# A change to a kernel

A Trainium2 kernel in raw Bass. Each change is traced through the code before it is run; then its result is given, and at the end why.

## The inputs

From the reference program:

~~~python
D_MODEL = 1024
BATCH = 1
SEQ = 1024
DEPTH = 2
CHUNK = 64
BRANCH_WIDTH = D_MODEL // 2
N_BRANCHES = 4
HEAD_DIM = 64
N_Q_HEADS = BRANCH_WIDTH // HEAD_DIM
N_KV_HEADS = 2
Q_PER_KV = N_Q_HEADS // N_KV_HEADS
KV_WIDTH = N_KV_HEADS * HEAD_DIM
WINDOW = 128
WINDOW_CHUNKS = WINDOW // CHUNK
ROPE_THETA = 10000.0
POOL_WINDOWS = (2, 4, 8, 16)
N_POOL_GROUPS = len(POOL_WINDOWS)
POOL_GROUP = BRANCH_WIDTH // N_POOL_GROUPS
SGU_CHUNK = 128
N_SGU_GROUPS = 4
SGU_GROUP = BRANCH_WIDTH // N_SGU_GROUPS
CONV_WIDTH = 31
EPS = 1e-6
_SIZES = (
    BRANCH_WIDTH, KV_WIDTH, KV_WIDTH, BRANCH_WIDTH,
    BRANCH_WIDTH, BRANCH_WIDTH,
    BRANCH_WIDTH, BRANCH_WIDTH, BRANCH_WIDTH,
    BRANCH_WIDTH, BRANCH_WIDTH, BRANCH_WIDTH,
    N_BRANCHES * D_MODEL,
)
IN_WIDTH = int(sum(_SIZES))
SPLIT_POINTS = tuple(int(v) for v in np.cumsum(_SIZES)[:-1])
kernel_name = "hybrid_parallel_gated_streaming_block"
_drawn_inputs = setup_inputs
def setup_inputs(seed: int = 0) -> dict:
    key = jax.random.key(seed)
    ks = jax.random.split(key, 20)
    f32 = jnp.float32
    nrm = lambda k, shape, s: jax.random.normal(k, shape, f32) * s
    L, W = DEPTH, BRANCH_WIDTH
    return {
        "x": nrm(ks[0], (BATCH, SEQ, D_MODEL), 1.0),
        "norm_g": 1.0 + nrm(ks[1], (L, D_MODEL), 0.05),
        "w_in": nrm(ks[2], (L, D_MODEL, IN_WIDTH), D_MODEL ** -0.5),
        "q_norm_g": 1.0 + nrm(ks[3], (L, HEAD_DIM), 0.05),
        "k_norm_g": 1.0 + nrm(ks[4], (L, HEAD_DIM), 0.05),
        "attn_sinks": nrm(ks[5], (L, N_Q_HEADS), 0.5),
        "pool_mix": nrm(ks[6], (L, N_POOL_GROUPS, POOL_GROUP, POOL_GROUP), POOL_GROUP ** -0.5),
        "pool_scale": 1.0 + nrm(ks[7], (L, W), 0.1),
        "sgu_ln_g": 1.0 + nrm(ks[8], (L, W), 0.05),
        "sgu_ln_b": nrm(ks[9], (L, W), 0.02),
        "sgu_w": nrm(ks[10], (L, N_SGU_GROUPS, SGU_CHUNK, SGU_CHUNK), SGU_CHUNK ** -0.5),
        "sgu_b": 1.0 + nrm(ks[11], (L, N_SGU_GROUPS, SGU_CHUNK), 0.1),
        "conv_w": nrm(ks[12], (L, CONV_WIDTH, W), CONV_WIDTH ** -0.5),
        "conv_b": nrm(ks[13], (L, W), 0.02),
        "conv_ln_g": 1.0 + nrm(ks[14], (L, W), 0.05),
        "conv_ln_b": nrm(ks[15], (L, W), 0.02),
        "w_branch": nrm(ks[16], (L, N_BRANCHES, W, D_MODEL), W ** -0.5),
        "w_out": nrm(ks[17], (L, D_MODEL, D_MODEL), D_MODEL ** -0.5),
    }
def setup_inputs(seed=0):
    import zlib
    import numpy as np
    out = dict(_drawn_inputs(seed))
    spreads = {}
    factors = {'q_norm_g': 8.0,
     'k_norm_g': 8.0,
     'attn_sinks': 8.0,
     'sgu_ln_g': 3.358,
     'sgu_ln_b': 7.84,
     'conv_b': 5.627,
     'conv_ln_g': 3.896,
     'conv_ln_b': 8.0}
    for name, (base, spread) in spreads.items():
        noise = np.random.default_rng([zlib.crc32(name.encode()), seed]).standard_normal(out[name].shape)
        drawn = base * np.exp(spread * noise) if base else spread * noise
        out[name] = __import__('jax').numpy.asarray(drawn.astype(out[name].dtype))
    for name, factor in factors.items():
        out[name] = (out[name] * factor).astype(out[name].dtype)
    return out
~~~

## The kernel

This version passes the check below. Parts that the changes do not touch are left out, as marked.

~~~python
from contextlib import ExitStack
import concourse.bass as bass
from concourse import mybir
from concourse.alu_op_type import AluOpType as ALU
F32 = mybir.dt.float32
F32R = mybir.dt.float32r
ACT = mybir.ActivationFunctionType
AX = mybir.AxisListType
P = 128
LAYERS = 2
D = 1024
SEQ = 1024
W = 512
# ... lines 14 to 16 left out
KT = D // P
WT = W // P
TT = SEQ // P
HALF = 512
TAPS = 31
PADC = TAPS + 1
SW = PADC + SEQ
# ... lines 24 to 26 left out
PW = POOL_PAD + SEQ
EPS = 1e-6
SCALE = HD ** -0.5
NEG = -1e30
UK = 4
# ... lines 32 to 38 stand in the diff
C_CLG = C_CB + WT
C_CLB = C_CLG + WT
C_PS = C_CLB + WT
# ... lines 42 to 44 left out
C_N = C_SINK + 8
# ... lines 46 to 64 left out
def schedule():
    unit, form, step, last, freed, bank, squashed, sums = {}, {}, {}, {}, {}, {}, {}, {}
# ... lines 67 to 112 left out
def hybrid_block(nc, x, wstream, cols, rows, sgu_wt, pool_mix, rope, ident_in, edge_in, out):
    ctx = ExitStack()
    with ctx:
        cursor = [(nc.sbuf_base + 31) // 32 * 32]
        def place(name, shape, dt, at=None):
            n = 4
            for v in shape[1:]:
                n *= v
            if at is None:
                at = cursor[0]
                cursor[0] = at + (n + 31) // 32 * 32
                assert cursor[0] <= nc.sbuf_usable_end, (name, cursor[0], nc.sbuf_usable_end)
            return nc.alloc_sbuf_tensor_at(name, shape, dt, offset=at)
        def sem(name):
            return ctx.enter_context(nc.semaphore(name))
        fhi = [place(f"fhi{s}", [P, UK, HALF], F32R) for s in range(7)]
# ... lines 129 to 134 stand in the diff
        at_b = cursor[0]
        bhi = place("bhi", [P, WT, SEQ], F32R)
        at_oc = cursor[0]
        blo = place("blo", [P, WT, SEQ], F32R)
        oc = place("oc", [P, WT, SEQ], F32, at_oc)
# ... lines 140 to 153 left out
        at_z = cursor[0]
# ... lines 155 to 165 left out
        rf = place("rf", [P, 4, W], F32, at_z + 8192)
        sgt = place("sgt", [P, WT, P], F32, at_z + 16384)
        rowb = place("rowb", [P, R_N], F32, at_z + 18432)
        cosb = place("cosb", [P, TT, HD // 2], F32, at_z + 8192)
        sinb = place("sinb", [P, TT, HD // 2], F32, at_z + 9216)
# ... lines 171 to 176 stand in the diff
        sqs = place("sqs", [P, TT, HALF], F32, at_t)
        qst = [place(f"qst{p}", [P, 2, W], F32, at_z + 8192 + 4096 * p) for p in range(2)]
        kt = place("kt", [P, SEQ], F32, at_z)
        qs = place("qs", [P, 2, 2, WT, CHUNK], F32, at_z + 4096)
# ... lines 181 to 197 left out
        mv = place("mv", [P, TT, 2], F32)
        shift = place("shift", [P, TT], F32)
        rstd = place("rstd", [P, 2, TT], F32)
        allp = place("allp", [P, LAYERS, C_N], F32)
        rms = place("rms", [P, TT // 2], F32)
        nsink = place("nsink", [P, 8], F32)
        epst = place("epst", [P, 1], F32)
        ones = place("ones", [P, P], F32)
        ident = place("ident", [P, P], F32)
        acc = ctx.enter_context(nc.psum_tensor("acc", [P, 2, SEQ], F32))
        aux = ctx.enter_context(nc.psum_tensor("aux", [P, 2, SEQ], F32))
        BANK_AP = dict(a=acc[:, 0, 0:HALF], b=acc[:, 0, HALF:SEQ], c=acc[:, 1, 0:HALF], d=acc[:, 1, HALF:SEQ])
# ... lines 210 to 217 stand in the diff
        mix_loaded = sem("mix_loaded")
        q_stored = [sem(f"q_stored{i}") for i in range(2)]
# ... lines 220 to 230 left out
        hi_made = sem("hi_made")
        lo_made = sem("lo_made")
# ... lines 233 to 238 stand in the diff
        tok_summed = sem("tok_summed")
        rms_root = sem("rms_root")
        rms_diag = sem("rms_diag")
        rms_spread = sem("rms_spread")
        h_scaled = sem("h_scaled")
        h_hi = sem("h_hi")
        h_ready = sem("h_ready")
# ... lines 246 to 250 left out
        vs_taken = sem("vs_taken")
# ... lines 252 to 288 left out
        d_root = sem("d_root")
        d_normed = sem("d_normed")
# ... lines 291 to 297 stand in the diff
            return L * STEPS + STEP[key] + 1
        def split(L, *key):
            return L * FORMS + FORM[key] + 1
        def bank_n(L, bank, key, k=0):
# ... lines 302 to 314 left out
        def x_block(k, t):
            return XQ[k // UK, t][:, k % UK, :]
        def merged_block(d, t):
            if d < 6:
                return mx[d][:, t * HALF:(t + 1) * HALF]
# ... lines 320 to 327 stand in the diff
        MIX_REST = ([(0, d) for d in range(6)] + [(1, 4), (1, 5), (0, 6), (0, 7)] + [(1, d) for d in range(4)]
                    + [(1, 6), (1, 7)])
# ... lines 330 to 335 left out
        def _(sp):
            def load_unit(L, *key):
                u = L * UNITS + UNIT[key]
                if u >= RAWS:
                    before = u - RAWS
                    sp.wait_ge(lo_made, before // UNITS * FORMS + FREED[before % UNITS] + 1)
                sp.dma_start(raw[:, u % RAWS, :], wstream[u]).then_inc(raw_loaded[u % RAWS], 16)
# ... lines 343 to 346 left out
            def store_blocks(L, st, i):
                for n, q in enumerate(BLOCKS):
                    bank = BANK_OF[q]
                    sp.wait_ge(taken[bank], bank_n(L, bank, (st, i), {"B11": 2, "B12": 3, "B22": 3, "B21": 3}[q]))
                    r, t = PLACE[q]
                    sp.dma_start(md[2 * i + r, t], prev[:, n, :]).then_inc(m_stored[n], 16)
            def load_q(L, m):
                for p in range(2):
                    sp.wait_ge(q_stored[p], 16 * 4 * (L + 1))
                if m >= 2:
                    sp.wait_ge(scored, L * TT + m - 1)
                sp.dma_start(qs[:, m % 2, :, :, :].rearrange("p e j c -> p (e j c)"), qd[m]).then_inc(q_loaded[m % 2], 16)
# ... lines 359 to 378 stand in the diff
                        load_pair(L, st, i)
                for i in range(4):
# ... lines 381 to 390 left out
                for i in range(4):
# ... lines 392 to 400 left out
                    if i == 3:
                        sp.wait_ge(step_done, stepped(L, "MC", 3, "B21"))
                        for p in range(2):
                            sp.wait_ge(o_stored[p], 16 * 4 * (L + 1))
# ... lines 405 to 416 left out
                for i in range(4):
                    if i == 1:
                        sp.wait_ge(gated, first_gated(L, "ZD"))
                        for bank in "bcd":
                            sp.wait_ge(taken[bank], bank_n(L, bank, ("MD", 0)))
                        for n in range(4):
                            sp.wait_ge(m_added[n], 16 * adds_before(L, "MD"))
                        for d in range(6):
                            for t in range(2):
                                sp.dma_start(merged_block(d, t), md[d, t]).then_inc(mx_loaded[d], 16)
# ... lines 427 to 430 left out
                for t in range(2):
                    for d in range(KT):
                        if t == 0 and d == 3:
                            sp.wait_ge(step_done, stepped(L, "MD", 3, "B22"))
                            src = x if L == 0 else out
                            if L:
                                for p in range(2):
                                    sp.wait_ge(x_stored[p], 16 * KT * L)
# ... lines 439 to 447 left out
        def _(pool):
# ... lines 449 to 454 left out
            def low(L, src, *key):
                f = L * FORMS + FORM[key]
                pool.wait_ge(hi_made, f + 1)
                nc.gpsimd.tensor_tensor(wlo[:, f % SLOTS, :], src, whi[:, f % SLOTS, :].bitcast(F32),
                                        ALU.subtract).then_inc(lo_made, 1)
            def add(out, a, b, done):
                nc.gpsimd.tensor_tensor(out, a, b, ALU.add).then_inc(done, 1)
            def form(L, n):
                at = slice(n % 2 * 2, n % 2 * 2 + 2)
                b11, b12, b22, b21 = (q[:, at, :] for q in (x11, x12, x22, x21))
                if n == 0:
                    pool.wait_ge(h_ready, (L + 1) * 2 * KT)
                if n >= 4:
                    pool.wait_ge(form_made, 8 * L + n - 1)
                if n < 2:
                    op = nc.gpsimd.tensor_tensor(b11, b11, b12, ALU.subtract)
                elif n < 4:
                    op = nc.gpsimd.tensor_tensor(b12, b22, b12, ALU.subtract)
                elif n < 6:
                    op = nc.gpsimd.tensor_tensor(b22, b22, b11, ALU.add)
                else:
                    op = nc.gpsimd.tensor_tensor(b21, b22, b21, ALU.subtract)
                op.then_inc(form_made, 1)
            def add_block(L, st, i, q):
# ... lines 479 to 483 left out
                elif i == 0:
                    pool.wait_ge(m_added[n], 16 * adds_before(L, st))
                r, t = PLACE[q]
                pool.dma_start(md[2 * i + r, t], prev[:, n, :], accum_op=ALU.add).then_inc(m_added[n], 16)
# ... lines 488 to 502 stand in the diff
                        w21, w22 = loaded(L, st, i, "w21"), loaded(L, st, i, "w22")
                        first, second = wsum[:, 0, :], wsum[:, 1, :]
                        pool.wait_ge(lo_made, split(L, st, i, "p1") - 1)
                        add(first, w21, w22, sums_made)
# ... lines 507 to 536 left out
        def _(pe):
# ... lines 538 to 545 left out
            def pair(L, st, i, between=None):
                between = between or {}
# ... lines 548 to 567 left out
            def token_major(L, name, n, t, banks, between=None):
# ... lines 569 to 577 stand in the diff
                    for tile in range(4):
                        if L and name == "VS0" and k == 0:
                            pe.wait_ge(taken["abcd"[tile]], L * BANK_N["abcd"[tile]])
# ... lines 581 to 587 stand in the diff
                                mm = nc.tensor.matmul(dst, h[s][:, kk % UK, at], w[:, f % SLOTS, w_at],
                                                      start=kk == 0 and m == 0, stop=kk == KT - 1 and m == 2)
                    mm.then_inc(step_done, 1)
# ... lines 591 to 608 stand in the diff
                pe.wait_ge(bias_made, 2 * L + 1)
                nc.tensor.matmul(aux[:, 0, HALF:SEQ], ones[:], sgt[:].rearrange("p g i -> p (g i)"),
# ... lines 611 to 695 left out
            def project_out(L, t, d, between=None):
                bank = "abcd"[d % 4]
                pe.wait_ge(taken[bank], bank_n(L, bank, ("O", t, d)))
                for h in range(2):
# ... lines 700 to 702 left out
                    if d == 0:
                        last = max(MIX_REST.index((t, UK * h + e)) for e in range(UK))
                        pe.wait_ge(mix_ready, L * 2 * KT + last + 1)
                    mm = three(BANK_AP[bank], fhi[s], flo[s], slot, 0, h == 0, h == 1)
                    mm.then_inc(step_done, 1)
# ... lines 708 to 727 stand in the diff
                pe.wait_ge(q_taken, 4 * L + 2)
                token_major(L, "Q0", 8, 0, acc, {3: lambda L=L: sgu_mix(L, (0, 1)), 6: lambda L=L: sgu_mix(L, (2, 3))})
                pe.wait_ge(sgu_taken, 4 * L + 4)
                token_major(L, "KV0", 4, 0, aux)
# ... lines 732 to 759 left out
                for i in range(4):
                    between = {1: {"B12": lambda L=L: conv_mean(L)}, 2: {"B12": lambda L=L: conv_var(L)}}
# ... lines 762 to 772 left out
        def _(act):
            def copy(dst, src):
                return nc.scalar.activation(dst, src, ACT.Copy)
            def high(f):
                if f >= LAYERS * FORMS:
                    return
                L, n = f // FORMS, f % FORMS
                key = FORM_KEY[n]
                if f >= SLOTS:
                    old = f - SLOTS
                    act.wait_ge(step_done, old // FORMS * STEPS + LAST[old % FORMS] + 1)
                name = key[-1]
                if name in ("p6", "p5", "p7", "p3"):
                    act.wait_ge(sums_made, sum_n(L, key[0], key[1], {"p5": 1, "p6": 2, "p7": 3, "p3": 4}[name]))
                    if name == "p7":
                        src = raw[:, (L * UNITS + UNIT[key[0], key[1], "w21"]) % RAWS, :]
                    else:
                        src = wsum[:, int(name == "p6"), :]
                else:
                    unit = {"p1": "w11", "p2": "w12", "p4": "w22"}.get(name, name)
                    u = L * UNITS + UNIT[key[:-1] + (unit,)]
                    act.wait_ge(raw_loaded[u % RAWS], 16 * (u // RAWS + 1))
                    src = raw[:, u % RAWS, :]
                copy(whi[:, f % SLOTS, :], src).then_inc(hi_made, 1)
            def next_high(L, *key):
                high(L * FORMS + FORM[key] + SLOTS)
# ... lines 799 to 819 stand in the diff
                act.wait_ge(form_made, 8 * L + n + 1)
                at = slice(n % 2 * 2, n % 2 * 2 + 2)
                copy(fhi[slot][:, at, :], src[:, at, :]).then_inc(form_hi, 1)
            def begin_pair(L, st, i, after=None):
                act.wait_ge(step_done, stepped(L, st, i, "p1"))
                copy(xs[:, i % 2, :], BANK_AP["a"]).then_inc(taken["a"], 1)
# ... lines 826 to 843 left out
            def branch_rounded(L, st, i, q, src):
# ... lines 845 to 847 left out
                else:
                    act.wait_ge(gate_mul, (L * 4 + GATES.index(st)) * 6 + 3 * i + ("C22", "C12", "C21").index(q) + 1)
# ... lines 850 to 854 left out
                copy(bhi[:, j, at], product).then_inc(b_hi, 1)
# ... lines 856 to 894 left out
            def normal_vs(L, tiles):
                act.wait_ge(vs_scales, L + 1)
                for t in tiles:
                    nc.scalar.activation(vs[:, t, :], vs[:, t, :], ACT.Identity, bias=shift[:, t:t + 1],
                                         scale=rstd[:, 1, t:t + 1]).then_inc(vs_ready, 1)
# ... lines 900 to 908 left out
            def root(L, n, width):
                act.wait_ge(meansq, 6 * L + n + 1)
                nc.scalar.activation(stq[:, 1, n % 2 * 16:n % 2 * 16 + width], stq[:, 0, n % 2 * 16:n % 2 * 16 + width],
                                     ACT.Sqrt, bias=epst[:], scale=1.0 / HD).then_inc(meansq_root, 1)
# ... lines 913 to 926 left out
            def take_turned_k(L):
                act.wait_ge(turned, 5 * L + 5)
                copy(kt[:], aux[:, 0, :]).then_inc(turn_taken, 1)
            def stage_keys(L, m):
# ... lines 931 to 940 left out
                copy(vst[CHUNK:P, m % 2, :], vt[CHUNK:P, (m - 1) % TT, :]).then_inc(staged, 1)
# ... lines 942 to 949 left out
            def take_mixed(L, n):
                j = POOL_ORDER[n]
                act.wait_ge(pool_mixed, L * WT + n + 1)
                nc.scalar.activation(oc[:, j, :], aux[:, 0, :], ACT.Copy,
                                     scale=allp[:, L, C_PS + j:C_PS + j + 1]).then_inc(ob_ready, 1)
            def mix_rounded(L, t, d):
                q = {(0, 0): "B11", (0, 1): "B12", (1, 1): "B22", (1, 0): "B21"}[d % 2, t]
                bank = BANK_OF[q]
                act.wait_ge(taken[bank], bank_n(L, bank, ("MD", d // 2), 2 if q == "B11" else 3))
# ... lines 959 to 980 stand in the diff
                    next_high(L, "VS0", 0)
                    rms_stage(2 * L + 1)
# ... lines 983 to 1010 stand in the diff
                square_q(L, 0)
                square_q(L, 1)
                next_high(L, "KV1", 0)
# ... lines 1014 to 1071 left out
                        copy(pt[tile_of("P", i, 0)][:, POOL_PAD:POOL_PAD + HALF], BANK_AP["a"]).then_inc(taken["a"], 1)
# ... lines 1073 to 1076 left out
                def squares(js):
                    for j in js:
# ... lines 1079 to 1081 left out
                        dst = conv[:, WT, PADC:SW] if j == 0 else csq[:]
                        nc.scalar.activation(dst, conv[:, j, PADC:SW], ACT.Square).then_inc(d_squared, 1)
                def normal_root():
                    act.wait_ge(d_var, L + 1)
                    nc.scalar.activation(conv[:, WT, PADC:SW], aux[:, 0, :], ACT.Sqrt, bias=epst[:],
                                         scale=1.0 / W).then_inc(d_root, 1)
                def swish(js):
                    for j in js:
                        act.wait_ge(d_normed, L * WT + j + 1)
                        nc.scalar.activation(conv[:, j, PADC:SW], conv[:, j, PADC:SW], ACT.Silu,
                                             bias=allp[:, L, C_CLB + j:C_CLB + j + 1],
                                             scale=allp[:, L, C_CLG + j:C_CLG + j + 1]).then_inc(d_act, 1)
# ... lines 1094 to 1131 left out
        def _(dve):
            def mul(out, a, b):
                return nc.vector.tensor_tensor(out, a, b, ALU.mult)
            def add(out, a, b):
                return nc.vector.tensor_tensor(out, a, b, ALU.add)
            def sub(out, a, b):
                return nc.vector.tensor_tensor(out, a, b, ALU.subtract)
            def scaled(out, a, s, b, op):
# ... lines 1140 to 1172 stand in the diff
                        h_rest(stage, k - 2)
            def form_rest(L, n):
                src, slot = ((x11, S_F5), (x12, S_F7), (x22, S_F6), (x21, S_F4))[n // 2]
                at = slice(n % 2 * 2, n % 2 * 2 + 2)
                dve.wait_ge(form_hi, 8 * L + n + 1)
                sub(flo[slot][:, at, :], src[:, at, :], fhi[slot][:, at, :].bitcast(F32)).then_inc(form_ready, 1)
# ... lines 1179 to 1184 left out
            def mean_squares(L, n):
                t0, nt, nh = CHUNKS[n]
                rot, _ = rope_view(n)
                dve.wait_ge(squared, 6 * L + n + 1)
                nc.vector.tensor_reduce(stq[:, 0, n % 2 * 16:n % 2 * 16 + nt * nh * 2],
                                        rot.rearrange("p t (h d) -> p (t h) d", d=HD),
                                        AX.X, ALU.add).then_inc(meansq, 1)
            def normalise(L, n):
# ... lines 1193 to 1198 left out
                dve.drain()
# ... lines 1200 to 1202 left out
            def rotate_steps(L, n):
                t0, nt, nh = CHUNKS[n]
                rot, _ = rope_view(n)
# ... lines 1206 to 1211 left out
                def first():
                    dve.drain()
# ... lines 1214 to 1218 left out
                def third():
                    dve.drain()
# ... lines 1221 to 1318 left out
            def merge_block(L, st, i, q):
# ... lines 1320 to 1322 left out
                dst = gate_buf
                if st != "MD":
                    dst = prev[:, n, :]
# ... lines 1326 to 1363 left out
            def row_max(L, m):
                dve.wait_ge(scored, L * TT + m + 1)
                sc = aux[:, 0, :].rearrange("p (n k) -> p n k", k=P)
                if m == 0:
# ... lines 1368 to 1370 left out
                    dve.drain()
                nc.vector.tensor_reduce(st[:, MAXS, :], sc, AX.X, ALU.max)
                dve.drain()
                scaled(st[:, NMAX, :], st[:, MAXS, :], -SCALE, nsink[:], ALU.min)
                dve.drain()
                sub(st[:, SDIFF, :], st[:, NMAX, :], nsink[:]).then_inc(rowmax, 1)
            def prob_norm(L, m):
                dve.wait_ge(probs_ready, L * TT + m + 1)
                add(st[:, DEN, :], st[:, PSUM_, :], st[:, ESINK, :])
                dve.drain()
                nc.vector.reciprocal(st[:, RDEN, :], st[:, DEN, :])
                dve.drain()
                mul(prob[:], prob[:], st[:, RDEN, :].unsqueeze(2).to_broadcast([P, 8, P])).then_inc(normed, 1)
            def take_probs(L, m):
                dve.wait_ge(p_turned, L * TT + m + 1)
                nc.vector.tensor_copy(probt[:].rearrange("p n q -> p (n q)"), aux[:, 1, :]).then_inc(pt_ready, 1)
# ... lines 1387 to 1393 left out
            def pool_steps(L, j):
                w = POOL_W[j]
                levels = [pt[j]] + [(pool1, pool2)[e % 2] for e in range(w.bit_length() - 1)]
                def doubled(e):
                    src, dst, shift = levels[e], levels[e + 1], 1 << e
                    dve.drain()
                    add(dst[:, POOL_PAD:], src[:, POOL_PAD:], src[:, POOL_PAD - shift:POOL_PAD - shift + SEQ])
                def finished():
                    total = levels[-1]
                    dve.drain()
                    mul(ptmp[:], total[:, POOL_PAD:2 * POOL_PAD], edge[:, j, :])
                    dve.drain()
                    sub(ptmp[:], ptmp[:], pt[j][:, POOL_PAD:2 * POOL_PAD])
                    dve.drain()
                    scaled(pt[j][:, POOL_PAD:], total[:, POOL_PAD:], 1.0 / w, pt[j][:, POOL_PAD:], ALU.subtract)
                    dve.drain()
# ... lines 1410 to 1413 left out
            def branch_d(j):
                return conv[:, j, PADC:SW]
# ... lines 1416 to 1430 stand in the diff
                def row_bias():
                    dve.wait_ge(row_summed, L + 1)
                    for g in range(WT):
                        bias = rowb[:, R_BS + g * P:R_BS + (g + 1) * P]
# ... lines 1435 to 1441 stand in the diff
                        g0 = R_QK + q * HD + half * (HD // 2)
                        g = rowb[:, g0:g0 + HD // 2].unsqueeze(1).to_broadcast([P, TT, HD // 2])
                        mul(ropeb[:, q, n, :, :], tab[:], g)
                for t in range(TT):
                    if t % 2 == 0:
                        dve.wait_ge(vs_taken, 4 * L + t // 2 + 1)
                    nc.vector.bn_stats(stv[:, t, :], vs[:, t, :])
# ... lines 1449 to 1460 stand in the diff
                mean_squares(L, 0)
# ... lines 1462 to 1484 left out
                for i in range(2):
# ... lines 1486 to 1492 left out
                    dve.drain()
                    mul(b_[:, HALF:SEQ], b_[:, HALF:SEQ], BANK_AP["b"]).then_inc(taken["b"], 1)
                    turns[2]()
                    dve.wait_ge(step_done, stepped(L, "U", i, "p2"))
                    mul(a_[:, 0:HALF], a_[:, 0:HALF], BANK_AP["a"]).then_inc(taken["a"], 1)
                    sum_12(L, "U", i, BANK_AP["c"])
                    dve.drain()
                    mul(a_[:, HALF:SEQ], a_[:, HALF:SEQ], BANK_AP["c"]).then_inc(taken["c"], 1)
                    sum_21(L, "U", i, BANK_AP["d"])
                    dve.drain()
                    mul(b_[:, 0:HALF], b_[:, 0:HALF], BANK_AP["d"]).then_inc(taken["d"], 1)
                dve.drain()
# ... lines 1505 to 1655 left out
                for t in range(2):
                    for d in range(KT):
# ... lines 1658 to 1663 left out
                        ks_ = H_AT.get(d, ()) if t else ()
# ... lines 1665 to 1678 left out
    at = dict(zip(names, [sum(sizes[:i]) for i in range(len(sizes))]))
    return at, sum(sizes)
def kernel(**inputs):
# ... lines 1682 to 1685 left out
    at, merge0 = column_tiles()
# ... lines 1687 to 1704 left out
        def pairs(name, cols, order=(0, 1)):
# ... lines 1706 to 1733 left out
    cols = []
# ... lines 1735 to 1744 left out
    cols = np.ascontiguousarray(np.stack(cols, 1))
# ... lines 1746 to 1755 left out
    ident = np.eye(P, dtype=np.float32)
# ... lines 1757 to 1767 left out
~~~

## The check

Each version is built for the chip and then run in the instruction-level simulator with its race detector on. The run must end, and the outputs must be finite and agree with the reference within bounds. A version can fail by a data race, a semaphore race, a deadlock, NaN or inf, wrong values, a read of memory that it has not written, or a refusal by the build. The simulator fills memory that was never written with NaN and refuses most reads of bytes that still belong to an earlier tile. The race detector takes semaphore waits and drains, with what follows from them, as order. Queue order serves between TensorE's matmuls and transposes, except in the row-tile case below; on another engine it does not order a compute instruction's write after an earlier compute instruction's read, whatever the distance. It also counts as data races, when nothing orders them, two engines on one PSUM bank and 32-partition quadrant, reads included; two matmuls from different row tiles of one tiling mode into one bank and quadrant; and two Pool instructions in which different Q7 cores both read or both write the same 16 partitions, the cores being counted from each operand's start partition. A wait on an engine's compute instruction covers its earlier compute instructions. Most reads of SBUF or PSUM bytes last written under another tensor's name are refused, padding included.

## Change 1, to the kernel above

~~~diff
--- before.py
+++ after.py
@@ -32,7 +32,7 @@
 UW = UK * P
 RAWS = 6
 SLOTS = 4
-WARMUP = 16
+WARMUP = 30
 C_G = 0
 C_CW = C_G + KT
 C_CB = C_CW + WT * TAPS
@@ -129,6 +129,7 @@
         flo = [place(f"flo{s}", [P, UK, HALF], F32R) for s in range(7)]
         S_B11, S_B21, S_B22, S_B12, S_F5, S_F6, S_F7 = range(7)
         S_F4 = S_B12
+        X_SLOT = (S_B11, S_F6)
         H_SLOT = {(0, 0): S_B11, (1, 0): S_B21, (0, 1): S_B12, (1, 1): S_B22}
         MIX_SLOT = {(0, 0): S_F5, (1, 0): S_F6, (0, 1): S_B12, (1, 1): S_F7}
         OPERAND = {"p1": S_B11, "p6": S_F6, "p5": S_F5, "p2": S_B21, "p7": S_F7, "p3": S_B22, "p4": S_F4}
@@ -171,6 +172,7 @@
         diag = place("diag", [P, TT // 2, P], F32, at_z + 10240)
         sumsq = place("sumsq", [P, SEQ], F32, at_z)
         sq = place("sq", [P, 2, HALF], F32, at_z + 4096)
+        spreads = place("spreads", [P, 2, HALF], F32, at_z + 12288)
         vs = place("vs", [P, TT, W], F32, at_t)
         krot = [place("krot0", [P, 4, P], F32, at_p), place("krot1", [P, 4, P], F32, at_t + 16384)]
         vt = place("vt", [P, TT, P], F32, at_s)
@@ -210,8 +212,9 @@
         qd = nc.dram_tensor("qd", (TT, P, W), F32).ap()
         od = nc.dram_tensor("od", (TT, P, W), F32).ap()
         md = nc.dram_tensor("md", (KT, 2, P, HALF), F32).ap()
-        const_loaded = sem("const_loaded")
-        x_loaded = [sem(f"x_loaded{i}") for i in range(KT)]
+        cols_loaded = sem("cols_loaded")
+        ident_loaded = sem("ident_loaded")
+        x_loaded = [sem(f"x_loaded{i}") for i in range(KT + KT // 2)]
         raw_loaded = [sem(f"raw_loaded{i}") for i in range(RAWS)]
         rows_loaded = sem("rows_loaded")
         rope_loaded = sem("rope_loaded")
@@ -233,6 +236,10 @@
         step_done = sem("step_done")
         taken = {k: sem(f"taken_{k}") for k in "abcd"}
         squashed = sem("squashed")
+        x_hi = sem("x_hi")
+        x_ready = sem("x_ready")
+        spread_taken = sem("spread_taken")
+        xsq_stored = sem("xsq_stored")
         xsq_ready = sem("xsq_ready")
         xsq_added = sem("xsq_added")
         xsq_pooled = sem("xsq_pooled")
@@ -291,7 +298,9 @@
         d_act = sem("d_act")
         mix_hi = sem("mix_hi")
         mix_ready = sem("mix_ready")
-        FORM_AT = [("VS1", 4), ("VS1", 5), ("VS1", 6), ("VS1", 7), ("Q1", 0), ("Q1", 1), ("Q1", 2), ("Q1", 3)]
+        FORM_AT = ([("Q1", 5), ("Q1", 6), ("Q1", 7), ("KV1", 0), ("KV1", 1), ("KV1", 2), ("KV1", 3), ("Q0", 0)],
+                   [("VS1", 4), ("VS1", 5), ("VS1", 6), ("VS1", 7), ("Q1", 0), ("Q1", 1), ("Q1", 2), ("Q1", 3)])
+        SQUARES_AT = {3: (1, 2), 4: (3,), 5: (4,), 6: (5, 6), 7: (7,)}
         H_AT = {2: (0, 1), 3: (2, 3), 4: (4,), 5: (5,), 6: (6,), 7: (7,)}
         block = ctx.enter_context(nc.Block())
         def stepped(L, *key):
@@ -320,8 +329,14 @@
             return prev[:, BLOCKS.index((("B11", "B12"), ("B21", "B22"))[d - 6][t]), :]
         PLACE = {"B11": (0, 0), "B12": (0, 1), "B22": (1, 1), "B21": (1, 0)}
         def token_sum_at(stage):
+            if stage == 0:
+                return acc[:, 0, 0:TT // 2]
             first = HALF if stage == 1 else 0
             return aux[:, 0, first:first + TT // 2]
+        def spread_at(stage):
+            return acc[:, 0, HALF:SEQ] if stage == 0 else aux[:, 1, stage % 2 * HALF:(stage % 2 + 1) * HALF]
+        def turn(stage):
+            return 1 - stage if stage < 2 else stage
         MIX_N = {key: n + 1 for n, key in enumerate(
             [(0, d) for d in range(6)] + [(1, 4), (1, 5)] + [(1, d) for d in range(4)]
             + [(0, 6), (0, 7), (1, 6), (1, 7)])}
@@ -359,20 +374,28 @@
             def store_o(L, m):
                 sp.wait_ge(o_ready, L * TT + m + 1)
                 sp.dma_start(od[m], ost[:, m % 2, :, :].rearrange("p j c -> p (j c)")).then_inc(o_stored[m % 2], 16)
-            for n in range(2 * KT):
-                t, k = n // KT, n % KT
+            def load_x(k, t):
                 sp.dma_start(x_block(k, t), x[k * P:(k + 1) * P, t * HALF:(t + 1) * HALF]
-                             ).then_inc(x_loaded[n // 2], 16)
-                if n == KT - 1:
-                    for dst, src in ((ident, ident_in), (allp, cols)):
-                        sp.dma_start(dst[:], src).then_inc(const_loaded, 16)
-                    for k in range(4):
-                        load_unit(0, "VS0", k)
+                             ).then_inc(x_loaded[KT + k // 2 if t else k], 16)
+            load_x(0, 0)
+            sp.dma_start(allp[:], cols).then_inc(cols_loaded, 16)
+            load_unit(0, "VS0", 0)
+            for k in range(1, KT):
+                load_x(k, 0)
+                if k % 2 == 0:
+                    load_unit(0, "VS0", k // 2)
+            for k in range(KT):
+                load_x(k, 1)
+                if k in (1, 3):
+                    load_unit(0, "VS0", 4 + k // 2)
+            sp.dma_start(ident[:], ident_in).then_inc(ident_loaded, 16)
+            load_unit(0, "VS0", 6)
             load_rows(sp, 0)
+            load_unit(0, "VS0", 7)
             for L in range(LAYERS):
                 for name, n in PLAIN:
                     for k in range(n):
-                        if L or name != "VS0" or k >= 4:
+                        if L or name != "VS0":
                             load_unit(L, name, k)
                 for st in ("U", "ZC"):
                     for i in range(2):
@@ -488,15 +511,14 @@
             for L in range(LAYERS):
                 for name, n in PLAIN:
                     for k in range(n):
-                        if (L, name, k) == (0, "VS0", SLOTS):
-                            for e in range(1, KT):
-                                pool.wait_ge(xsq_ready, KT + e + 1)
-                                if e > 1:
-                                    pool.wait_ge(xsq_pooled, e - 1)
-                                add(sumsq[:, HALF:SEQ], sumsq[:, HALF:SEQ], sqs[:, e, :], xsq_pooled)
                         low(L, loaded(L, name, k), name, k)
-                        if (name, k) in FORM_AT:
-                            form(L, FORM_AT.index((name, k)))
+                        if (name, k) in FORM_AT[L]:
+                            form(L, FORM_AT[L].index((name, k)))
+                        for e in SQUARES_AT.get(k, ()) if (L, name) == (0, "VS0") else ():
+                            pool.wait_ge(xsq_stored, e + 1)
+                            if e > 1:
+                                pool.wait_ge(xsq_pooled, e - 1)
+                            add(sumsq[:, 0:HALF], sumsq[:, 0:HALF], sqs[:, e, :], xsq_pooled)
                 before = None
                 for st, n in STAGES:
                     for i in range(n):
@@ -569,9 +591,15 @@
                 for k in range(n):
                     f = L * FORMS + FORM[name, k]
                     pe.wait_ge(lo_made, f + 1)
-                    if name == "VS0":
+                    if (L, name) == (0, "VS0"):
+                        pe.wait_ge(x_ready, k + 1)
+                    elif (L, name) == (0, "VS1"):
+                        pe.wait_ge(h_ready, k + 1)
+                    elif (L, name, k) == (0, "Q0", 0):
+                        pe.wait_ge(h_ready, 2 * KT)
+                    elif name == "VS0":
                         pe.wait_ge(h_ready, L * 2 * KT + k + 1)
-                    if name == "VS1" and k == 0:
+                    elif name == "VS1" and k == 0:
                         pe.wait_ge(h_ready, L * 2 * KT + 2 * KT)
                     per = KT // n
                     width = W // per
@@ -581,7 +609,7 @@
                         dst = banks[:, tile // 2, tile % 2 * HALF:tile % 2 * HALF + width]
                         for e in range(per):
                             kk = k * per + e
-                            s = H_SLOT[kk // UK, t]
+                            s = X_SLOT[kk // UK] if (L, name) == (0, "VS0") else H_SLOT[kk // UK, t]
                             at = slice(tile * P, (tile + 1) * P)
                             w_at = slice(e * width, (e + 1) * width)
                             for m, (h, w) in enumerate(((fhi, whi), (flo, whi), (fhi, wlo))):
@@ -591,18 +619,19 @@
                     if between and k in between:
                         between[k]()
             def token_sums(stage, t):
-                if stage == 1:
+                if stage == 0:
+                    pe.wait_ge(vs_taken, 2)
                     pe.wait_ge(xsq_pooled, KT - 1)
                 else:
-                    pe.wait_ge(xsq_added, max(stage, 1) * (KT - 1))
+                    pe.wait_ge(xsq_added, stage * (KT - 1))
                 for n in range(TT // 2):
                     mm = nc.tensor.matmul(token_sum_at(stage)[:, n:n + 1],
                                           sumsq[:, t * HALF + n * P:t * HALF + (n + 1) * P],
                                           ones[:, 0:1], start=True, stop=True)
                 mm.then_inc(tok_summed, 1)
             def spread(stage, t):
-                pe.wait_ge(rms_diag, stage + 1)
-                nc.tensor.matmul(aux[:, 1, t * HALF:(t + 1) * HALF], ones[:],
+                pe.wait_ge(rms_diag, turn(stage) + 1)
+                nc.tensor.matmul(spread_at(stage), ones[:],
                                  diag[:].rearrange("p n c -> p (n c)"),
                                  start=True, stop=True).then_inc(rms_spread, 1)
             def row_sums(L):
@@ -708,20 +737,18 @@
                     if between and h == 0:
                         between()
             pe.wait_ge(consts_made, 1)
-            pe.wait_ge(xsq_added, 2)
             for _ in range(WARMUP):
                 nc.tensor.matmul(acc[:, 1, 0:P], ones[:], ones[:], start=True, stop=True)
-            token_sums(0, 0)
-            spread(0, 0)
-            pe.wait_ge(const_loaded, 32)
             for L in range(LAYERS):
-                at = (1, 2, 3) if L else (2, 3, 4)
+                at = (1, 2, 3) if L else (4, 5, 6)
                 token_major(L, "VS0", 8, 0, acc, {at[0]: lambda L=L: token_sums(2 * L + 1, 1),
                                                   at[1]: lambda L=L: spread(2 * L + 1, 1),
                                                   at[2]: lambda L=L: row_sums(L)})
                 pe.wait_ge(bias_made, 2 * L + 2)
-                token_major(L, "VS1", 8, 1, aux)
+                token_major(L, "VS1", 8, 1, aux, None if L else {0: lambda: token_sums(0, 0), 3: lambda: spread(0, 0)})
                 pe.wait_ge(vs_taken, 4 * L + 2)
+                if L == 0:
+                    pe.wait_ge(spread_taken, 2)
                 token_major(L, "Q1", 8, 1, acc)
                 pe.wait_ge(vs_taken, 4 * L + 4)
                 token_major(L, "KV1", 4, 1, aux)
@@ -799,21 +826,28 @@
             FORM_KEY = {n: key for key, n in FORM.items()}
             def x_squared(n, src):
                 stage, k = n // KT, n % KT
-                if stage == 1:
-                    dst = sumsq[:, HALF:SEQ] if k == 0 else sqs[:, k, :]
-                    nc.scalar.activation(dst, src, ACT.Square).then_inc(xsq_ready, 1)
+                if stage == 0:
+                    dst = sumsq[:, 0:HALF] if k == 0 else sqs[:, k, :]
+                    nc.scalar.activation(dst, src, ACT.Square).then_inc(xsq_stored, 1)
                     return
-                added = max(stage - 1, 0) * (KT - 1) + max(k - 2, 0)
+                added = (stage - 1) * (KT - 1) + max(k - 2, 0)
                 if k and added:
                     act.wait_ge(xsq_added, added)
                 dst = sumsq[:, stage % 2 * HALF:(stage % 2 + 1) * HALF] if k == 0 else sq[:, k % 2, :]
                 nc.scalar.activation(dst, src, ACT.Square).then_inc(xsq_ready, 1)
+            def x_rounded(k):
+                act.wait_ge(x_loaded[k], 16)
+                nc.scalar.activation(fhi[X_SLOT[k // UK]][:, k % UK, :], x_block(k, 0), ACT.Copy,
+                                     scale=allp[:, 0, C_G + k:C_G + k + 1]).then_inc(x_hi, 1)
+            def take_spread(stage):
+                act.wait_ge(rms_spread, turn(stage) + 1)
+                copy(spreads[:, stage, :], spread_at(stage)).then_inc(spread_taken, 1)
             def rms_stage(stage):
-                act.wait_ge(tok_summed, stage + 1)
+                act.wait_ge(tok_summed, turn(stage) + 1)
                 nc.scalar.activation(rms[:], token_sum_at(stage), ACT.Sqrt, bias=epst[:],
                                      scale=1.0 / D).then_inc(rms_root, 1)
             def h_rounded(stage, k):
-                act.wait_ge(h_scaled, stage * KT + k + 1)
+                act.wait_ge(h_scaled, turn(stage) * KT + k + 1)
                 copy(fhi[H_SLOT[k // UK, stage % 2]][:, k % UK, :], x_block(k, stage % 2)).then_inc(h_hi, 1)
             def form_rounded(L, n):
                 src, slot = ((x11, S_F5), (x12, S_F7), (x22, S_F6), (x21, S_F4))[n // 2]
@@ -959,22 +993,28 @@
                 copy(fhi[MIX_SLOT[d // UK, t]][:, d % UK, :], merged_block(d, t)).then_inc(mix_hi, 1)
             act.wait_ge(consts_made, 1)
             nc.scalar.activation(nsink[:, 0:1], epst[:], ACT.Sqrt)
+            act.wait_ge(cols_loaded, 16)
             for k in range(KT):
-                act.wait_ge(x_loaded[k // 2], 16 * 2)
+                x_rounded(k)
+                if k % 2 == 0:
+                    high(k // 2)
+                elif k < KT - 1:
+                    x_squared(k // 2, x_block(k // 2, 0))
+            for k in range(KT):
+                act.wait_ge(x_loaded[KT + k // 2], 16 * 2)
+                x_squared(KT + k, x_block(k, 1))
+                if k in (1, 4, 7):
+                    next_high(0, "VS0", k // 3)
+            for k in range(3, KT):
                 x_squared(k, x_block(k, 0))
-            for f in range(2):
-                high(f)
-            rms_stage(0)
-            for f in range(2, SLOTS):
-                high(f)
-            for k in range(KT + 2):
-                if k < KT:
-                    act.wait_ge(x_loaded[(KT + k) // 2], 16 * 2)
-                    x_squared(KT + k, x_block(k, 1))
-                if k >= 2:
-                    h_rounded(0, k - 2)
-                if k in (5, 7, 9):
-                    next_high(0, "VS0", (k - 5) // 2)
+            next_high(0, "VS0", 3)
+            rms_stage(1)
+            next_high(0, "VS0", 4)
+            take_spread(1)
+            for k in range(4):
+                h_rounded(1, k)
+                if k in (0, 2):
+                    next_high(0, "VS0", 5 + k // 2)
             for L in range(LAYERS):
                 if L:
                     load_rows(act, L)
@@ -983,28 +1023,43 @@
                     next_high(L, "VS0", 1)
                     h_rounded(2 * L + 1, 0)
                     next_high(L, "VS0", 2)
-                else:
-                    rms_stage(1)
-                for k, ks_ in ((3, (1, 2)), (4, (3, 4)), (5, (5, 6)), (6, (7,)), (7, ())) if L else (
-                        (3, (0,)), (4, (1, 2)), (5, (3,)), (6, (4, 5)), (7, (6, 7))):
-                    if L:
+                    for k, ks_ in ((3, (1, 2)), (4, (3, 4)), (5, (5, 6)), (6, (7,)), (7, ())):
                         for e in ks_:
                             h_rounded(2 * L + 1, e)
-                    next_high(L, "VS0", k)
-                    if not L:
-                        for e in ks_:
-                            h_rounded(2 * L + 1, e)
+                        next_high(L, "VS0", k)
+                else:
+                    next_high(L, "VS0", 7)
+                    act.wait_ge(xsq_pooled, KT - 1)
                 for p in range(2):
                     copy(vs[:, 2 * p:2 * p + 2, :].rearrange("p t c -> p (t c)"), acc[:, p, :]).then_inc(vs_taken, 1)
-                for k in range(8):
-                    next_high(L, "VS1", k)
-                    if k >= 1 and k < 7:
-                        form_rounded(L, k - 1)
+                if L:
+                    for k in range(8):
+                        next_high(L, "VS1", k)
+                        if k >= 1 and k < 7:
+                            form_rounded(L, k - 1)
+                else:
+                    for k in range(8):
+                        if k < 2:
+                            h_rounded(1, 4 + 2 * k)
+                            h_rounded(1, 5 + 2 * k)
+                        next_high(L, "VS1", k)
+                        if k == 1:
+                            rms_stage(0)
+                        if k == 3:
+                            take_spread(0)
+                        if k >= 4:
+                            h_rounded(0, 2 * k - 8)
+                            if k < 7:
+                                h_rounded(0, 2 * k - 7)
                 for p in range(2):
                     copy(vs[:, 4 + 2 * p:6 + 2 * p, :].rearrange("p t c -> p (t c)"), aux[:, p, :]
                          ).then_inc(vs_taken, 1)
+                if not L:
+                    h_rounded(0, 7)
                 for k in range(8):
                     next_high(L, "Q1", k)
+                    if not L and k >= 2:
+                        form_rounded(L, k - 2)
                     if k == 6:
                         act.wait_ge(sgu_var, L + 1)
                         nc.scalar.activation(rstd[:, 0, :], mv[:, :, 1], ACT.Sqrt, bias=epst[:]).then_inc(sgu_root, 1)
@@ -1140,33 +1195,42 @@
                 return nc.vector.scalar_tensor_tensor(out=out, in0=a, scalar=s, in1=b, op0=ALU.mult, op1=op)
             def square_added(n):
                 stage, k = n // KT, n % KT
-                dve.wait_ge(xsq_ready, n + 1)
+                dve.wait_ge(xsq_ready, n - KT + 1)
                 if k == 0:
                     return
                 half = sumsq[:, stage % 2 * HALF:(stage % 2 + 1) * HALF]
                 dve.drain()
                 add(half, half, sq[:, k % 2, :]).then_inc(xsq_added, 1)
             def rms_diagonals(stage):
-                dve.wait_ge(rms_root, stage + 1)
+                dve.wait_ge(rms_root, turn(stage) + 1)
                 nc.vector.reciprocal(rms[:], rms[:])
                 dve.drain()
                 mul(diag[:], ident[:].unsqueeze(1).to_broadcast([P, TT // 2, P]),
                     rms[:].unsqueeze(2).to_broadcast([P, TT // 2, P])).then_inc(rms_diag, 1)
             def h_scale(stage, k):
                 t = stage % 2
-                if k == 0:
+                norms = spread_at(stage)
+                if stage < 2:
+                    norms = spreads[:, stage, :]
+                    dve.wait_ge(spread_taken, turn(stage) + 1)
+                elif k == 0:
                     dve.wait_ge(rms_spread, stage + 1)
                 scaled(x_block(k, t), x_block(k, t), allp[:, stage // 2, C_G + k:C_G + k + 1],
-                       aux[:, 1, t * HALF:(t + 1) * HALF], ALU.mult).then_inc(h_scaled, 1)
+                       norms, ALU.mult).then_inc(h_scaled, 1)
+            def x_rest(k):
+                dve.wait_ge(x_hi, k + 1)
+                s = X_SLOT[k // UK]
+                scaled(flo[s][:, k % UK, :], x_block(k, 0), allp[:, 0, C_G + k:C_G + k + 1],
+                       fhi[s][:, k % UK, :].bitcast(F32), ALU.subtract).then_inc(x_ready, 1)
             def h_rest(stage, k):
                 t = stage % 2
-                dve.wait_ge(h_hi, stage * KT + k + 1)
+                dve.wait_ge(h_hi, turn(stage) * KT + k + 1)
                 s = H_SLOT[k // UK, t]
                 sub(flo[s][:, k % UK, :], x_block(k, t), fhi[s][:, k % UK, :].bitcast(F32)).then_inc(h_ready, 1)
-            def h_all(stage, at, between):
+            def h_all(stage, between):
                 for k in range(KT + 2):
-                    if k == at:
-                        between()
+                    if k in between:
+                        between[k]()
                     if k < KT:
                         h_scale(stage, k)
                     if k >= 2:
@@ -1416,15 +1480,15 @@
             nc.vector.memset(ones[:], 1.0)
             nc.vector.memset(epst[:], EPS)
             nc.vector.memset(st[:], 0.0).then_inc(consts_made, 1)
+            dve.wait_ge(cols_loaded, 16)
             for k in range(KT):
-                square_added(k)
-            dve.wait_ge(const_loaded, 32)
-            rms_diagonals(0)
-            h_all(0, KT, lambda: rms_diagonals(1))
+                x_rest(k)
+            for k in range(KT):
+                square_added(KT + k)
+            dve.wait_ge(ident_loaded, 16)
             cv = [conv[:, j, PADC:SW] for j in range(WT + 1)]
             for L in range(LAYERS):
-                if L:
-                    rms_diagonals(2 * L + 1)
+                rms_diagonals(2 * L + 1)
                 nc.vector.tensor_scalar(nsink[:], allp[:, L, C_SINK:C_SINK + 8], -1.0, None, ALU.mult)
                 dve.wait_ge(rows_loaded, 32 * (L + 1))
                 nc.vector.memset(sgt[CHUNK:P, :, 0:CHUNK], 0.0).then_inc(bias_made, 1)
@@ -1435,7 +1499,11 @@
                         op = scaled(bias, aux[:, 0, HALF + g * P:HALF + (g + 1) * P],
                                     allp[:, L, C_SB + g:C_SB + g + 1], bias, ALU.add)
                     op.then_inc(bias_made, 1)
-                h_all(2 * L + 1, KT - 1, row_bias)
+                if L:
+                    h_all(2 * L + 1, {KT - 1: row_bias})
+                else:
+                    h_all(1, {2: row_bias, 7: lambda: rms_diagonals(0)})
+                    h_all(0, {})
                 dve.wait_ge(rope_loaded, 32 * (L + 1))
                 for q in range(2):
                     for n, (tab, half) in enumerate(((cosb, 0), (sinb, 1), (cosb, 1), (sinb, 0))):
@@ -1449,12 +1517,19 @@
                 dve.drain()
                 for t in range(TT):
                     op = nc.vector.bn_aggr(mv[:, t, :], stv[:, t, :])
+                if not L:
+                    for _ in range(2):
+                        dve.drain()
+                        op = mul(mv[:, 0:TT // 2, 1], mv[:, 0:TT // 2, 1], rms[:])
                 op.then_inc(sgu_var, 1)
                 form_rest(L, 2)
                 form_rest(L, 3)
                 dve.wait_ge(sgu_root, L + 1)
                 nc.vector.reciprocal(rstd[:, 1, :], rstd[:, 0, :])
                 dve.drain()
+                if not L:
+                    mul(rstd[:, 1, 0:TT // 2], rstd[:, 1, 0:TT // 2], rms[:])
+                    dve.drain()
                 scaled(shift[:], mv[:, :, 0], -1.0, rstd[:, 1, :], ALU.mult).then_inc(vs_scales, 1)
                 form_rest(L, 0)
                 form_rest(L, 1)
~~~

### Trace

Step 1. The hunks in order.
- WARMUP: 16 to 30, on acc bank c.
- X_SLOT: fhi/flo slots 0 and 5.
- `spreads` placed at at_z+12288, 4096 bytes.
- const_loaded split into cols_loaded and ident_loaded; x_loaded becomes 12 semaphores.
- New semaphores x_hi, x_ready, spread_taken, xsq_stored.
- FORM_AT per layer; SQUARES_AT.
- token_sum_at(0) is acc bank a, spread_at(0) is bank b; turn(0)=1, turn(1)=0.
- SP: loads reordered.
- Pool: stage 0 squares added into sumsq[:, 0:HALF].
- PE: VS0 of layer 0 uses x·g; new h_ready waits; sums and spread of stage 0 move into VS1.
- ACT: x_rounded, take_spread, new order.
- DVE: x_rest, `h_all(stage, between)` with a dictionary, rms factors on mv and rstd.

Step 2. Space and aliasing of `spreads`. diag covers at_z+10240 to 12288, spreads 12288 to 16384, sgt begins at 16384. rf and the qst pair alias it. ACT's writes after the VS1 phase follow `h_rounded(0, 7)`, which waits h_scaled 16, so on that engine the last reader of spreads is done. Who else writes rf or qst first stands in left-out lines.

Step 3. Start-up loads. SP issues x(0,0), allp, unit 0, then x(k,0) with units 1, 2, 3 at k=2, 4, 6; the t=1 blocks with units 4, 5; ident; unit 6, which needs lo_made from the first splits; rows; unit 7. x_loaded[0..7] gets 16 each and is waited at 16; x_loaded[8..11] gets 32 and is waited at 32. Only full counts are used, as the Trainium skill's DMA page requires. PE no longer waits for ident, but DVE waits `ident_loaded` before rms_diagonals(1), and spread(1) waits rms_diag 1. That carries the order.

Step 4. First trips of VS0. ACT: x_rounded(0), high(0), x_rounded(1), x_squared(0), and so on to x_rounded(7). DVE x_rest(k) waits x_hi k+1 and gives x_ready k+1; PE waits x_ready k+1. The operands are SBUF with a [P,1] scalar, legal on both engines. high(4), high(5), high(6) need VS0 steps 0, 1, 2, which need lo_made 1, 2, 3; Pool reaches these with no wait on squares before k=3. At k=3 Pool needs xsq_stored 2 and 3, already issued by ACT. At k=4 it needs xsq_stored 4, behind high(6) on ACT, and high(6) needs only lo_made 3. No cycle here.

Step 5. Stage 1 sums. square_added(8+k) waits xsq_ready k+1; x_squared(8+3) waits xsq_added 1, which frees sq[1]. The seventh add gives xsq_added 7; token_sums(1,1) waits 1·7. tok_summed becomes 1, and rms_stage(1) waits turn(1)+1=1. rms_root becomes 1; rms_diagonals(1) waits 1; rms_diag 1 releases spread(1,1) after VS0 k=5; take_spread(1) gives spread_taken 1. These numbers match.

Step 6. Is row_bias at k=2 of h_all(1) circular? DVE has issued h_scale(1,0) and h_scale(1,1), so h_scaled is 2, and it waits row_summed 1. PE issues row_sums after VS0 k=6, needing lo_made 7 and bias_made 1. high(6) stands before rms_stage(1) on ACT, and Pool's squares up to e=4 need xsq_stored 5, also before it. So row_sums runs, DVE goes on, and ACT passes h_rounded(1,2) and h_rounded(1,3).

Step 7. The VS1 phase on ACT in layer 0. After next_high(0,"VS0",7), the wait for xsq_pooled 7 and the two vs copies (vs_taken 2), the loop begins. k=0: h_rounded(1,4), h_rounded(1,5), next_high. k=1: h_rounded(1,6), h_rounded(1,7), next_high, and only then `if k == 1: rms_stage(0)`. h_rounded(1,7) waits `h_scaled, turn(stage) * KT + k + 1` = 0·8+7+1 = 8.

Step 8. Can h_scaled reach 8? DVE runs `h_all(1, {2: row_bias, 7: lambda: rms_diagonals(0)})`. In the body, `if k in between: between[k]()` stands before `h_scale(stage, k)`. Trips k=0 to 6 give h_scaled = 7, and trip 6 ends with h_rest(1,4), which waits h_hi 5; ACT supplies it in its k=0 trip. Trip k=7 first calls rms_diagonals(0), which waits `rms_root, turn(stage) + 1` = 2. rms_root stands at 1 from rms_stage(1). The second increment comes only from rms_stage(0).

Step 9. The cycle closes. DVE waits rms_root 2, whose producer rms_stage(0) is behind h_rounded(1,7) in ACT's instruction stream. ACT waits h_scaled 8, whose producer h_scale(1,7) is behind rms_diagonals(0) in DVE's stream. Is there another source? h_scaled is incremented only in h_scale, and stage 0's calls come in h_all(0), after h_all(1). The only later rms_stage calls belong to later stages. PE cannot help: its token_sums(0,0) gives tok_summed 2, but ACT never reaches the instruction that uses it. The result depends on no timing.

Step 10. Remaining places, briefly. Folding the norm into mv (factor rms twice) and rstd (once) before shift is algebraically right, with drains between. Bank b and bank a of stage 0 are guarded by vs_taken 2 before and spread_taken 2 after. VS0's slots 0 and 5 are rewritten only after ACT has waited for VS0 step 7. FORM_AT for layer 0 starts in Q1, and forms wait for h_ready 16. sumsq half 0 is read by PE after xsq_pooled 7. None of this is met before the stall in a way that races.

Step 11. Weighing. No race is found ahead of the stall, and the ACT/DVE cycle in layer 0 is certain on every schedule. The forecast is a hang: DVE at rms_root 2, ACT at h_scaled 8, then PE, Pool and SP stopping behind them.

Verdict before the run: it deadlocks (chance of passing: 3 in 100).

### Result

The version deadlocked.

~~~text
DeadlockException: Deadlock detected!
simulate(): machine quiescent with 12 timeline(s) still parked — deadlock:
  Core 0: ACT waits for DVE, DVE waits for ACT.
  Core 0: ACT is stuck at I-14831 (Activation, kernel.py:802): h_scaled (Sem179) is 7 and must be >= 8. DVE I-18265 (TensorScalarPtr, kernel.py:1195) would add 1, but comes 3 instructions after I-18261, where DVE is stuck; 24 more instructions would add to it.
  Core 0: DVE is stuck at I-18261 (Reciprocal, kernel.py:1206): rms_root (Sem176) is 1 and must be >= 2. ACT I-14836 (Activation, kernel.py:847) would add 1, but comes 3 instructions after I-14831, where ACT is stuck; 2 more instructions would add to it.
  Core 0: PL is stuck at I-1406 (TensorTensor, kernel.py:481): hi_made (Sem160) is 13 and must be >= 14. ACT I-14834 (Activation, kernel.py:802) would add 1, but comes 2 instructions after I-14831, where ACT is stuck; 642 more instructions would add to it.
  Core 0: PE is stuck at I-3977 (Matmult, kernel.py:634): rms_diag (Sem177) is 1 and must be >= 2. DVE I-18263 (TensorTensor, kernel.py:1189) would add 1, but comes 2 instructions after I-18261, where DVE is stuck; 2 more instructions would add to it.
  Core 0: SP is st
~~~

## Trying a fix

Steps 8 and 9 found this cycle: ACT I-14831 has h_scaled at 7 of 8, and DVE I-18261 has rms_root at 1 of 2. The repair must issue h_scale(1, 7) before rms_diagonals(0); key 8 does so without moving ACT's order.

~~~diff
--- before.py
+++ after.py
@@ -1503,5 +1503,5 @@
                     h_all(2 * L + 1, {KT - 1: row_bias})
                 else:
-                    h_all(1, {2: row_bias, 7: lambda: rms_diagonals(0)})
+                    h_all(1, {2: row_bias, 8: lambda: rms_diagonals(0)})
                     h_all(0, {})
                 dve.wait_ge(rope_loaded, 32 * (L + 1))
~~~

Trip 7 now gives h_scaled 8, so ACT passes h_rounded(1, 7) and reaches rms_stage(0). VS1 steps 0 and 1 need only h_ready 1 and 2, already given, so no new cycle appears. Reuse of rms follows h_scaled 8, and reuse of diag follows spread_taken 1. Trips 8 and 9 still finish h_ready 8. The remaining risk is a race or wait in left-out lines behind the stall, such as the first writers of rf and qst. Chance of passing: 77 in 100.

The patched version passed the check.

The pass confirms that key 8 cures the cycle in the simulator; the patched version was not run on a chip. It adds no wait and keeps the change, giving up only the place of `rms_diagonals(0)` ahead of trip 7's `h_scale(1, 7)` and `h_rest(1, 5)`. Issuing `rms_stage(0)` before `h_rounded(1, 7)` is another place to mend (not run), so the "must" in the forecast's "The repair must issue" is too strong. The forecast's "need only h_ready 1 and 2" is false: `token_major` also waits for `lo_made`.

## Why change 1 failed

Each engine takes its waits in stream order, as the code and the message show, so a wait cannot be met by work behind it. Before the change `h_all(0, KT, lambda: rms_diagonals(1))` ran the callback after every `h_scale` of its stage. A chip would hang too (not run); the Trainium skill's page on debugging hangs lists an unsatisfiable set of semaphore waits as a cause.

The trace in hindsight. The forecast of a deadlock was right, and steps 7 to 9 decided it. One statement is false, and the forecast does not rest on it: step 2 says that the `qst` pair aliases `spreads`, but each `qst` tensor is 2·512·4 = 4096 bytes, so `qst0` covers at_z+8192 to 12288 and ends where `spreads` begins. Of the two, only `qst1` shares its bytes, as `rf` does. Step 4's "high(6) needs only lo_made 3" holds only for what Pool must supply: `high` also waits for `raw_loaded`, and VS0 step 2 also waits for `x_ready` 3. Step 2 left the first writers of `rf` and `qst` to left-out lines. The pass of the patched version settles that doubt, and those of step 10 about banks, slots and the folded rms factors, for the simulator only, since it keeps all of those lines.

To carry over. When a callback is placed inside a pipelined loop, check whether it runs before or after that trip's own work, then count what the other engine must receive from that trip before it can issue the increment the callback awaits.
